# A change to a kernel

A Trainium2 kernel in Tile. Each change is traced through the code before it is run; then its result is given, and at the end why.

## The inputs

From the reference program:

~~~python
D_MODEL = 1024
BATCH = 1
SEQ = 1024
DEPTH = 1
MIX_WIDTH = D_MODEL
POOL_WIDTH = MIX_WIDTH // 2
POOL_WINDOWS = (2, 4, 8, 16)
N_POOL_GROUPS = len(POOL_WINDOWS)
POOL_GROUP_DIM = POOL_WIDTH // N_POOL_GROUPS
ATTN_WIDTH = MIX_WIDTH - POOL_WIDTH
HEAD_DIM = 64
N_ATTN_HEADS = ATTN_WIDTH // HEAD_DIM
DILATED_BRANCHES = ((128, 1), (512, 4), (2048, 16))
ATTN_BLOCK = 128
IN_WIDTH = POOL_WIDTH + 3 * ATTN_WIDTH
N_REL_BUCKETS = 32
REL_MAX_EXACT = N_REL_BUCKETS // 2
REL_MAX_DISTANCE = 2048
N_EXPERTS = 32
TOP_K = 4
D_EXPERT = D_MODEL
SWIGLU_LIMIT = 7.0
SWIGLU_ALPHA = 1.702
MOE_BLOCK = 128
PLE_DIM = 256
NORM_EPS = 1e-6
NEG_INF = -1e30
kernel_name = "hybrid_pool_dilated_attn_moe_ple"
_drawn_inputs = setup_inputs
def setup_inputs(seed: int = 0) -> dict:
    key = jax.random.key(seed)
    ks = jax.random.split(key, 24)
    f32 = jnp.float32
    nrm = lambda k, shape, s: jax.random.normal(k, shape, f32) * s
    gain = lambda k, shape: 1.0 + 0.05 * jax.random.normal(k, shape, f32)
    return {
        "x": nrm(ks[0], (BATCH, SEQ, D_MODEL), 1.0),
        "p": nrm(ks[1], (DEPTH, BATCH, SEQ, PLE_DIM), 1.0),
        "g_mix": gain(ks[2], (DEPTH, D_MODEL)),
        "w_in": nrm(ks[3], (DEPTH, D_MODEL, IN_WIDTH), D_MODEL ** -0.5),
        "w_pool": nrm(ks[4], (DEPTH, N_POOL_GROUPS, POOL_GROUP_DIM, POOL_GROUP_DIM), POOL_GROUP_DIM ** -0.5),
        "pool_scale": gain(ks[5], (DEPTH, POOL_WIDTH)),
        "rel_bias": nrm(ks[6], (N_REL_BUCKETS, N_ATTN_HEADS), 0.5),
        "w_out": nrm(ks[7], (DEPTH, MIX_WIDTH, D_MODEL), MIX_WIDTH ** -0.5),
        "g_ffn": gain(ks[8], (DEPTH, D_MODEL)),
        "w_router": nrm(ks[9], (DEPTH, D_MODEL, N_EXPERTS), D_MODEL ** -0.5),
        "b_router": nrm(ks[10], (DEPTH, N_EXPERTS), 0.01),
        "w_gate_up": nrm(ks[11], (DEPTH, N_EXPERTS, D_MODEL, 2 * D_EXPERT), D_MODEL ** -0.5),
        "b_gate_up": nrm(ks[12], (DEPTH, N_EXPERTS, 2 * D_EXPERT), 0.01),
        "w_down": nrm(ks[13], (DEPTH, N_EXPERTS, D_EXPERT, D_MODEL), D_EXPERT ** -0.5),
        "b_down": nrm(ks[14], (DEPTH, N_EXPERTS, D_MODEL), 0.01),
        "g_ple": gain(ks[15], (DEPTH, D_MODEL)),
        "w_ple_gate": nrm(ks[16], (DEPTH, D_MODEL, D_MODEL), D_MODEL ** -0.5),
        "w_ple_proj": nrm(ks[17], (DEPTH, PLE_DIM, D_MODEL), PLE_DIM ** -0.5),
        "g_final": gain(ks[18], (D_MODEL,)),
    }
def setup_inputs(seed=0):
    import zlib
    import numpy as np
    out = dict(_drawn_inputs(seed))
    spreads = {}
    factors = {'b_gate_up': 8.0, 'b_down': 8.0, 'g_ple': 7.58}
    for name, (base, spread) in spreads.items():
        noise = np.random.default_rng([zlib.crc32(name.encode()), seed]).standard_normal(out[name].shape)
        drawn = base * np.exp(spread * noise) if base else spread * noise
        out[name] = __import__('jax').numpy.asarray(drawn.astype(out[name].dtype))
    for name, factor in factors.items():
        out[name] = (out[name] * factor).astype(out[name].dtype)
    return out
~~~

## The kernel

This version passes the check below. Parts that the changes do not touch are left out, as marked.

~~~python
import math
from contextlib import ExitStack
import numpy as np
import concourse.bass as bass
import concourse.tile as tile
from concourse import mybir
from concourse.bass import ds
from concourse._compat import with_exitstack
F32 = mybir.dt.float32
F32R = mybir.dt.float32r
BF = mybir.dt.bfloat16
I32 = mybir.dt.int32
U32 = mybir.dt.uint32
AF = mybir.ActivationFunctionType
OP = mybir.AluOpType
AX = mybir.AxisListType
PSUM = bass.MemoryType.PSUM
DRAM = bass.MemoryType.DRAM
D = 1024
T = 1024
NT = T // 128
NK = D // 128
NH = 8
NE = 32
# ... lines 25 to 37 stand in the diff
MAXROWS = 128 + 32 * max(REM)
def distance_tables():
    y = np.arange(RLEN)
    dist = 1023 - y
    n = np.maximum(dist, 1).astype(np.float32)
    large = 16 + (np.log(n / np.float32(16)) / np.float32(math.log(2048 / 16)) * np.float32(16)).astype(np.int32)
    bucket = np.where(dist < 16, dist, np.minimum(large, NBUCKET - 1))
    mult = np.zeros(RLEN, np.int32)
    for window, dil in ((128, 1), (512, 4), (2048, 16)):
        mult += (dist >= 0) & (dist <= window) & (dist % dil == 0)
    onehot = np.zeros((NBUCKET, RLEN), np.float32)
    ok = mult > 0
    onehot[bucket[ok], y[ok]] = -1.0
    add = np.full((1, RLEN), BIG, np.float32)
    add[0, ok] = -np.log(mult[ok].astype(np.float64)).astype(np.float32)
    return onehot, add
def row_bc(ap_1d, n, parts=128):
    return bass.AP(tensor=ap_1d.tensor, offset=ap_1d.offset, ap=[[0, parts], [1, n]])
@with_exitstack
def layer(ctx, tc, x, p, g_mix, w_in, w_pool, pool_scale, rel_bias, w_out, g_ffn, w_router,
          b_router, w_gate_up, b_gate_up, w_down, b_down, g_ple, w_ple_gate, w_ple_proj, g_final,
          onehot, addm, out, dbg=None):
    nc = tc.nc
    pe, act, dve, pool, sp = nc.tensor, nc.scalar, nc.vector, nc.gpsimd, nc.sync
    x, p, out = x[0], p[0, 0], out[0]
    w_in, w_out, w_router = w_in[0], w_out[0], w_router[0]
    w_gate_up, b_gate_up, w_down, b_down = w_gate_up[0], b_gate_up[0], w_down[0], b_down[0]
    w_ple_gate, w_ple_proj = w_ple_gate[0], w_ple_proj[0]
    consts = ctx.enter_context(tc.tile_pool(name="consts", bufs=1, side="left"))
    dr = ctx.enter_context(tc.tile_pool(name="dr", bufs=1, space=DRAM))
    ctx.enter_context(tc.manual_schedule())
    io = consts.tile([128, 128], I32, name="io")
# ... lines 70 to 75 stand in the diff
        pe.matmul(ps, wl, xh, start=False, stop=stop)
    def split(hi, lo, src):
        act.activation(hi, src, AF.Copy)
        dve.tensor_tensor(lo, src, hi.bitcast(F32), OP.subtract)
    def rstd_of(pl, ss):
        v = pl.tile([128, 1], F32, name="rv", bufs=3)
        dve.tensor_scalar(v, ss, 1.0 / D, 1e-6, op0=OP.mult, op1=OP.add)
        s = pl.tile([128, 1], F32, name="rs", bufs=3)
# ... lines 84 to 87 left out
        dve.scalar_tensor_tensor(a, r, v, r, op0=OP.mult, op1=OP.mult)
        dve.tensor_scalar(a, a, -0.5, 1.5, op0=OP.mult, op1=OP.add)
# ... lines 90 to 115 left out
    raw, wh, wl = {}, {}, {}
    def load_w(key, src, shape):
        raw[key] = stg.tile([128, 1024], F32, name="wr", bufs=min(3, nstg))
        sp.dma_start(raw[key].rearrange("p (k c) -> p k c", k=shape[0]), src)
    def split_w(key, shape):
        h = stg.tile([128, 1024], F32R, name="wh", bufs=nstg)
        l = stg.tile([128, 1024], F32R, name="wl", bufs=nstg)
        split(h, l, raw.pop(key))
        wh[key] = h.rearrange("p (k c) -> p k c", k=shape[0])
        wl[key] = l.rearrange("p (k c) -> p k c", k=shape[0])
# ... lines 126 to 172 left out
    stg_p = tc.tile_pool(name="stg2", bufs=1, side="right", reuse_waits="tile")
# ... lines 174 to 181 left out
    pool.iota(cnt, pattern=[[1, 16]], base=1, channel_multiplier=0, allow_small_or_imprecise_dtypes=True)
# ... lines 183 to 209 left out
        for half in range(2):
# ... lines 211 to 219 left out
    def window(g):
        u = ut[g % 2]
        src, w = u, 1
        a = 0
        while w < 2 << g:
            dst = ut[2 + a % 2]
            lo = 2 * w - 1
            dve.tensor_tensor(dst[:, lo:], src[:, lo:], src[:, lo - w:16 + T - w], OP.add)
            src, w, a = dst, 2 * w, a + 1
# ... lines 229 to 235 left out
        for half in range(2):
# ... lines 237 to 240 left out
    order = [0, 1, 2, 3, 4, 8, 5, 9, 6, 10, 7, 11]
# ... lines 242 to 287 left out
    mixb_p = tc.tile_pool(name="mixb", bufs=1, side="left", reuse_waits="tile")
    mixb = mixb_p.__enter__()
    mixB = mixb.tile([128, 4, T], F32, name="mixB")
    at_p = tc.tile_pool(name="at", bufs=1, side="right", reuse_waits="tile")
    at = at_p.__enter__()
# ... lines 293 to 301 left out
    SE, LS, ET, ON = {}, {}, {}, {}
# ... lines 303 to 325 left out
    def t_unit(u):
# ... lines 327 to 330 left out
        for s in range(2):
            se = SE.pop((u, s))
            for j0 in range(0, i + 1, 4):
# ... lines 334 to 337 left out
                dst = ET[u // 2, s][:, j0:j1, (i % 2) * 128:(i % 2) * 128 + 128]
# ... lines 339 to 379 left out
        if u >= 8 and u < 32 and u % 4 == 2:
            split_wo((u - 8) // 4)
            load_wo((u - 8) // 4 + 2)
        if 1 <= u <= 32:
            t_unit(u - 1)
        if u >= 2 and u % 2 == 1 or u == 33:
            pv((u - 3) // 2)
    split_wo(6)
# ... lines 388 to 394 stand in the diff
    psC = psC_p.__enter__()
    acc = dr.tile([T + MAXROWS, D], F32, name="acc")
    h2d = dr.tile([T + MAXROWS, D], F32, name="h2d")
    gffn = f3.tile([128, D], F32, name="gffn")
    act.dma_start(gffn, row_bc(g_ffn, D))
    wrt = f3.tile([128, NK, NE], F32, name="wrt")
# ... lines 401 to 411 stand in the diff
        sp.dma_start(xr[i], x[i * 128:(i + 1) * 128, :])
        h = f3.tile([128, NK, 128], F32R, name="mh", bufs=2)
        l = f3.tile([128, NK, 128], F32R, name="ml", bufs=2)
        for n, m in ((0, mixA), (1, mixB)):
            split(h[:, 4 * n:4 * n + 4, :], l[:, 4 * n:4 * n + 4, :], m[:, :, i * 128:(i + 1) * 128])
        ms[i] = (h, l)
    def out_gemm(i):
        ps1[i] = psC.tile([128, 2, 512], F32, name="x1", bufs=2)
        h, l = ms.pop(i)
        for k in range(NK):
            t = wo[k // 2]
            for b in range(2):
                s = slice(512 * b, 512 * b + 512)
                mm3(ps1[i][:, b, :], h[:, k, :], l[:, k, :], t[:, 2 * (k % 2), s], t[:, 2 * (k % 2) + 1, s],
                    k == 0, k == NK - 1)
    def out_tail(i):
        r0 = slice(i * 128, (i + 1) * 128)
        x1 = f3.tile([128, D], F32, name="x1", bufs=2)
        dve.tensor_tensor(x1, ps1.pop(i).rearrange("p b c -> p (b c)"), xr.pop(i), OP.add)
        sp.dma_start(acc[r0, :], x1)
        y = f3.tile([128, D], F32, name="y2", bufs=2)
        ss = f3.tile([128, 1], F32, name="ss", bufs=2)
        act.activation(y, x1, AF.Square, accum_out=ss)
        r = rstd_of(f3, ss)
# ... lines 436 to 443 stand in the diff
    LG = None if dbg is None else f3.tile([128, NT, NE], F32, name="LG")
    def route(i):
        y = Y2.pop(i)
        yT = f3.tile([128, NK, 128], F32, name="yT", bufs=2)
        for b in range(2):
            t = psC.tile([128, 4, 128], F32, name="t", bufs=2)
            for k in range(4):
                pe.transpose(t[:, k, :], y[:, (4 * b + k) * 128:(4 * b + k + 1) * 128], ident)
            act.activation(yT[:, 4 * b:4 * b + 4, :], t, AF.Copy)
        lp = psC.tile([128, NE], F32, name="lp", bufs=1)
        for k in range(NK):
            pe.matmul(lp, yT[:, k, :], wrt[:, k, :], start=(k == 0), stop=(k == NK - 1))
        lg = f3.tile([128, NE], F32, name="lg", bufs=2)
        dve.tensor_tensor(lg, lp, brt, OP.add)
# ... lines 458 to 466 left out
        dve.tensor_tensor(EQ[:, i], iota32[:, None, :].to_broadcast([128, 4, NE]),
                          f8[:, :, None].to_broadcast([128, 4, NE]), OP.is_equal)
        with nc.allow_low_precision(reason="zeros and ones"):
            dve.tensor_reduce(msk[:, i, :], EQ[:, i].rearrange("p k e -> p e k"), axis=AX.X, op=OP.add)
    prep_tile(0)
    for i in range(NT):
        if i + 1 < NT:
            prep_tile(i + 1)
        out_gemm(i)
        if i:
            route(i - 1)
        out_tail(i)
# ... lines 479 to 506 stand in the diff
        pe.matmul(pp[:, i + 1:, :], ones, msk[:, i:i + 1, :].to_broadcast([128, NT - 1 - i, NE]),
                  start=False, stop=False)
    pe.matmul(pp, tri, msk, start=False, stop=True)
    pc = psC.tile([128, NE], F32, name="lp", bufs=1)
    for i in range(NT):
        pe.matmul(pc, ones, msk[:, i, :], start=(i == 0), stop=(i == NT - 1))
# ... lines 513 to 522 stand in the diff
    dve.scalar_tensor_tensor(kcol, pk, 32.0, rcol, op0=OP.mult, op1=OP.add)
    above = rt.tile([NE, NE], F32, name="above")
    dve.tensor_scalar(above, krow, kcol, None, op0=OP.is_gt)
    rank = rt.tile([NE, 1], F32, name="rank")
    dve.tensor_reduce(rank, above, axis=AX.X, op=OP.add)
    perm = rt.tile([NE, NE], F32, name="perm")
    dve.tensor_scalar(perm, rank_row, rank, None, op0=OP.is_equal)
    cntc = rt.tile([NE, 2], F32, name="cntc")
    dve.tensor_copy(cntc[:, 0:1], pcol[:NE])
# ... lines 532 to 535 left out
    order = rt.tile([1, NE], I32, name="order")
# ... lines 537 to 572 left out
    pv_ = psC.tile([128, NT, NE], F32, name="x1", bufs=2)
    pg_ = psC.tile([128, NT, NE], F32, name="x1", bufs=2)
# ... lines 575 to 582 left out
    with nc.allow_low_precision(reason="exact parts"):
        dve.tensor_copy(aux[:, :, :, 1], pcol[:, :, None].to_broadcast([128, NT, NE]))
        pool.memset(aux[:, :, :, 2], 1.0)
        g = f3.tile([128, NT, NE], F32, name="gp")
        dve.tensor_copy(g, pg_)
        for c in range(3, 6):
            dve.tensor_copy(aux[:, :, :, c], g)
            if c < 5:
                dve.tensor_tensor(g, g, aux[:, :, :, c], OP.subtract)
    if dbg is not None and "rt" in dbg:
        sp.dma_start(dbg["lg"].rearrange("(i p) e -> p i e", p=128), LG)
        sp.dma_start(dbg["rt"], place)
        sp.dma_start(dbg["order"], order)
        sp.dma_start(dbg["spill"], spill)
        sp.dma_start(dbg["h2"], h2d[:T])
# ... lines 598 to 654 stand in the diff
    for s in range(NE + 1):
        if s < NE:
            chunks += [("g", s, k) for k in range(NK)]
        if s:
            chunks += [("d", s - 1, k) for k in range(4)]
    expert = {}
    raws, parts = {}, {}
    def load_chunk(c):
        kind, s, k = chunks[c]
        if s not in expert:
            expert[s] = sp.value_load(order[0:1, s:s + 1], min_val=0, max_val=NE - 1)
        e = expert[s]
        raws[c] = wp.tile([128, 2048], F32, name="raw", bufs=5)
        if kind == "g":
            sp.dma_start(raws[c], w_gate_up[ds(e, 1), k * 128:(k + 1) * 128, :].rearrange("a p c -> p (a c)"))
# ... lines 670 to 680 stand in the diff
        oh = mo.tile([128, NT, 128 + 128 * max(REM)], BF, name="oh", bufs=1)
        for i in range(NT):
            dve.tensor_scalar(oh[:, i, :w], slots[:, :w], place[:, i, s:s + 1], None, op0=OP.is_equal)
        S[s]["oh"] = oh
        sel = mo.tile([64, 128], F32R, name="sel", bufs=4)
        dve.tensor_copy(sel, perm2[:, s:s + 1].to_broadcast([64, 128]))
        S[s]["sel"] = sel
        if REM[s]:
            sel4 = mo.tile([128, 128], F32R, name="sel4", bufs=4)
            dve.tensor_scalar(sel4, blk, perm4[:, s:s + 1], None, op0=OP.mult)
            S[s]["sel4"] = sel4
    def lists(s):
        oh = S[s].pop("oh")
        n = 1 + REM[s]
        ps = psM.tile([128, 8, 6], F32, name="m", bufs=1)
        for b in range(n):
            for i in range(NT):
                pe.matmul(ps[:, b, :], oh[:, i, 128 * b:128 * b + 128], aux[:, i, s, :],
                          start=(i == 0), stop=(i == NT - 1))
        for b in range(n):
            gate = mo.tile([128, 1], F32, name=f"gate{b}", bufs=4)
            dve.tensor_reduce(gate, ps[:, b, 3:6], axis=AX.X, op=OP.add)
            tok = mo.tile([128, 1], F32, name="tok", bufs=2)
            dve.tensor_reduce(tok, ps[:, b, 0:2], axis=AX.X, op=OP.add)
            no = mo.tile([128, 1], F32, name="no", bufs=2)
            dve.tensor_scalar(no, ps[:, b, 2:3], -1.0, 1.0, op0=OP.mult, op1=OP.add)
            idx = mo.tile([128, 1], I32, name=f"idx{b}", bufs=4)
            if b == 0:
                dve.scalar_tensor_tensor(idx, no, spare, tok, op0=OP.mult, op1=OP.add)
                xg = mo.tile([128, D], F32, name="xg", bufs=2)
                src = h2d
# ... lines 712 to 718 stand in the diff
            S[s][b] = (gate, idx, xg)
    def x_main(s, b):
        xg = S[s][0][2]
        if b == 0:
            S[s]["xh"] = mo.tile([128, NK, 128], F32R, name="xh", bufs=2)
            S[s]["xl"] = mo.tile([128, NK, 128], F32R, name="xl", bufs=2)
        t = psM.tile([128, 4, 128], F32, name="m", bufs=1)
        for k in range(4):
            pe.transpose(t[:, k, :], xg[:, (4 * b + k) * 128:(4 * b + k + 1) * 128], ident)
        split(S[s]["xh"][:, 4 * b:4 * b + 4, :], S[s]["xl"][:, 4 * b:4 * b + 4, :], t)
    def quarters(src, name):
# ... lines 730 to 736 stand in the diff
        for b in range(1, 1 + REM[s]):
            S[s]["xr", b] = quarters(S[s][b][2], "xr")
    def gu_bias(s):
        S[s]["gu"] = psM.tile([128, 4, 512], F32, name="gu", bufs=1)
# ... lines 741 to 750 stand in the diff
        for b in range(1, 1 + REM[s]):
            if k == 0:
                S[s]["gur", b] = psM.tile([128, 512], F32, name="r" if b == 1 else "d", bufs=1)
                for a in range(2):
                    pe.matmul(S[s]["gur", b], S[s]["sel4"], bgr[:, a], start=(a == 0), stop=False)
            for j in range(4):
                pe.matmul(S[s]["gur", b][32 * j:32 * j + 32, :], S[s]["xr", b][:, k, :], raw[:, :, j, :],
                          start=False, stop=(k == NK - 1))
    def swiglu(g, u, w):
        sg = mo.tile([128, 512], F32, name="sg", bufs=2)[:, :w]
        uc = mo.tile([128, w], F32, name=f"uc{w}", bufs=2)
        act.activation(sg, g, AF.Sigmoid, scale=1.702)
        act.activation(uc, u, AF.Identity, bias=1.0)
        dve.tensor_scalar(uc, uc, 8.0, -6.0, op0=OP.min, op1=OP.max)
        dve.scalar_tensor_tensor(uc, sg, c7, uc, op0=OP.min, op1=OP.mult)
        dve.scalar_tensor_tensor(uc, g, 7.0, uc, op0=OP.min, op1=OP.mult)
        return uc
    def act_main(s):
        gu = S[s]["gu"]
        S[s]["a"] = [swiglu(gu[:, f, :], gu[:, 2 + f, :], 512) for f in range(2)]
    def act_rem(s):
        for b in range(1, 1 + REM[s]):
            r = S[s]["gur", b]
            S[s]["ar", b] = swiglu(r[:, :256], r[:, 256:], 256)
    def a_main(s, f):
        if f == 0:
            S[s]["ah"] = mo.tile([128, NK, 128], F32R, name="ah", bufs=2)
            S[s]["al"] = mo.tile([128, NK, 128], F32R, name="al", bufs=2)
        t = psM.tile([128, 4, 128], F32, name="m", bufs=1)
        for k in range(4):
            pe.transpose(t[:, k, :], S[s]["a"][f][:, k * 128:(k + 1) * 128], ident)
        split(S[s]["ah"][:, 4 * f:4 * f + 4, :], S[s]["al"][:, 4 * f:4 * f + 4, :], t)
    def a_rem(s):
# ... lines 784 to 799 stand in the diff
        if REM[s] and kp == 0:
            S[s]["dr"] = psM.tile([128, 2, 256], F32, name="r", bufs=1)
            for a in range(2):
                pe.matmul(S[s]["dr"][:, :REM[s], :], S[s]["sel4"],
                          bdr[:, a:a + 1, :].to_broadcast([128, REM[s], 256]), start=(a == 0), stop=False)
        for b in range(1, 1 + REM[s]):
            for kk in range(2):
                k = 2 * kp + kk
                for j in range(4):
                    pe.matmul(S[s]["dr"][32 * j:32 * j + 32, b - 1, :], S[s]["atr", b][:, k, :],
                              raw[:, kk, 256 * j:256 * j + 256], start=False,
                              stop=(k == NK - 1 and b == REM[s]))
    def add_rows(dst, idx, src):
        pool.indirect_dma_start(out=dst, out_offset=bass.IndirectOffsetOnAxis(ap=idx[:, :1], axis=0),
                                in_=src, in_offset=None, compute_op=OP.add)
    def y_out(s):
        gate, idx, _ = S[s][0]
        y = mo.tile([128, D], F32, name="y", bufs=2)
        act.activation(y, S[s]["d"].rearrange("p b c -> p (b c)"), AF.Copy, scale=gate)
# ... lines 819 to 879 stand in the diff
            nb = nc.values_load(spill[0:1, ds(i, 1)], min_val=0, max_val=T // 128)
            with tc.For_i(0, nb, 1):
                e = sp.value_load(order[0:1, ds(i, 1)], min_val=0, max_val=NE - 1)
                col = mo.tile([128, NT], F32, name="col", bufs=1)
                dve.tensor_tensor(col[:, :, None], place[:, :, ds(i, 1)],
                                  base[:, None, ds(i, 1)].to_broadcast([128, NT, 1]), OP.subtract)
                dve.tensor_scalar(base[:, ds(i, 1)], base[:, ds(i, 1)], 128.0, None, op0=OP.add)
                ax = mo.tile([128, NT, 6], BF, name="ax", bufs=1)
                dve.tensor_copy(ax[:, :, None, :], aux[:, :, ds(i, 1), :])
                sel = mo.tile([64, 128], F32R, name="sel", bufs=4)
                dve.tensor_copy(sel, perm2[:, ds(i, 1)].to_broadcast([64, 128]))
                oh = mo.tile([128, NT, 128], BF, name="oh", bufs=1)
                for t in range(NT):
                    dve.tensor_scalar(oh[:, t, :], slots[:, :128], col[:, t:t + 1], None, op0=OP.is_equal)
# ... lines 894 to 903 left out
                dve.scalar_tensor_tensor(idx, no, spare, tok, op0=OP.mult, op1=OP.add)
                xg = mo.tile([128, D], F32, name="xg", bufs=2)
                pool.indirect_dma_start(out=xg, out_offset=None, in_=h2d,
                                        in_offset=bass.IndirectOffsetOnAxis(ap=idx[:, :1], axis=0))
                def turned(src):
                    d = mo.tile([128, NK, 128], F32, name="xh", bufs=2)
                    for b in range(2):
                        t4 = psM.tile([128, 4, 128], F32, name="m", bufs=1)
                        for k in range(4):
                            pe.transpose(t4[:, k, :], src(4 * b + k), ident)
                        act.activation(d[:, 4 * b:4 * b + 4, :], t4, AF.Copy)
                    return d
                xT = turned(lambda k: xg[:, k * 128:(k + 1) * 128])
                gu = psM.tile([128, 4, 512], F32, name="gu", bufs=1)
# ... lines 918 to 947 stand in the diff
    psT_p = tc.tile_pool(name="psT", bufs=1, space=PSUM, reuse_waits="tile")
    psT = psT_p.__enter__()
    gple = tl.tile([128, D], F32, name="gple")
    act.dma_start(gple, row_bc(g_ple, D))
    gfin = tl.tile([128, D], F32, name="gfin")
    act.dma_start(gfin, row_bc(g_final, D))
    pgh = tl.tile([128, NK, D], F32R, name="pgh")
    pgl = tl.tile([128, NK, D], F32R, name="pgl")
    pjh = tl.tile([128, 2, D], F32R, name="pjh")
    pjl = tl.tile([128, 2, D], F32R, name="pjl")
    def load_tail(src, n, hi, lo):
        for k in range(n):
            raw = tl.tile([128, D], F32, name="praw", bufs=3)
            sp.dma_start(raw, src[k * 128:(k + 1) * 128, :])
# ... lines 962 to 973 left out
        dve.tensor_scalar(n, v.bitcast(I32), 1, None, op0=OP.arith_shift_right)
# ... lines 975 to 984 left out
        act.activation(dst, src, AF.Square, accum_out=ss)
        dve.scalar_tensor_tensor(dst, src, rsqrt(ss), gain, op0=OP.mult, op1=OP.mult)
# ... lines 987 to 1034 left out
def kernel(**inputs):
# ... lines 1036 to 1040 left out
    args = [nc.dram_tensor(n, a.shape, mybir.dt.from_np(a.dtype), kind="ExternalInput").ap()
            for n, a in arrays.items()]
    args.append(nc.dram_tensor("out_0", (1, T, D), F32, kind="ExternalOutput").ap())
# ... lines 1044 to 1047 left out
~~~

## The check

Each version is built for the chip and then run in the instruction-level simulator with its race detector on. The run must end, and the outputs must be finite and agree with the reference within bounds. A version can fail by a data race, a semaphore race, a deadlock, NaN or inf, wrong values, a read of memory that it has not written, or a refusal by the build. The simulator fills memory that was never written with NaN and refuses most reads of bytes that still belong to an earlier tile. Tile gives a tile its slot at its first write; tiles of one tag take their slots in the order in which the code first writes them, while other ready work may be reordered; a deadlock over slots is found when the kernel is built. The race detector takes semaphore waits and drains, with what follows from them, as order. Queue order serves between TensorE's matmuls and transposes, except in the row-tile case below; on another engine it does not order a compute instruction's write after an earlier compute instruction's read, whatever the distance. It also counts as data races, when nothing orders them, two engines on one PSUM bank and 32-partition quadrant, reads included; two matmuls from different row tiles of one tiling mode into one bank and quadrant; and two Pool instructions in which different Q7 cores both read or both write the same 16 partitions, the cores being counted from each operand's start partition. A wait on an engine's compute instruction covers its earlier compute instructions. Most reads of SBUF or PSUM bytes last written under another tensor's name are refused, padding included.

## Change 1, to the kernel above

~~~diff
--- before.py
+++ after.py
@@ -25,13 +25,13 @@
 NBUCKET = 32
 RLEN = 1152
 BIG = 1e30
-RANKS_2, RANKS_1 = 3, 20
+RANKS_2, RANKS_1 = 1, 18
 def processing_order():
     big, small = list(range(RANKS_1)), list(range(RANKS_1, NE))
     order = []
     for s in range(NE):
-        take_big = len(big) * (NE - s) >= 0 and (s * RANKS_1 // NE < (s + 1) * RANKS_1 // NE)
-        order.append(big.pop(0) if take_big else small.pop(0))
+        more = (s + 1) * RANKS_1 // NE > s * RANKS_1 // NE
+        order.append(big.pop(0) if more else small.pop(0))
     return order
 RANK = processing_order()
 REM = [2 if r < RANKS_2 else 1 if r < RANKS_1 else 0 for r in RANK]
@@ -70,6 +70,8 @@
     pool.iota(io, pattern=[[1, 128]], base=0, channel_multiplier=-1)
     ident = consts.tile([128, 128], F32, name="ident")
     dve.tensor_scalar(ident, io, 0.0, None, op0=OP.is_equal)
+    iota32 = consts.tile([128, NE], F32, name="iota32")
+    pool.iota(iota32, pattern=[[1, NE]], base=0, channel_multiplier=0, allow_small_or_imprecise_dtypes=True)
     def mm3(ps, wh, wl, xh, xl, start, stop):
         pe.matmul(ps, wh, xh, start=start, stop=False)
         pe.matmul(ps, wh, xl, start=False, stop=False)
@@ -388,7 +390,8 @@
     split_wo(7)
     for q in (psB_p, at_p, v_p):
         q.__exit__(None, None, None)
-    rt_p = tc.tile_pool(name="rt", bufs=1, side="left")
+    rt_p = tc.tile_pool(name="rt", bufs=1, side="right", reuse_waits="tile")
+    rt = rt_p.__enter__()
     f3_p = tc.tile_pool(name="f3", bufs=1, side="right", reuse_waits="tile")
     f3 = f3_p.__enter__()
     psC_p = tc.tile_pool(name="psC", bufs=1, space=PSUM, reuse_waits="tile")
@@ -401,11 +404,84 @@
     act.dma_start(wrt, w_router.rearrange("(k p) e -> p k e", p=128))
     brt = f3.tile([128, NE], F32, name="brt")
     act.dma_start(brt, row_bc(b_router, NE))
-    zero = f3.tile([MAXROWS // 2, D], F32, name="zero")
+    zero = f3.tile([128, D], F32, name="x1", bufs=2)[:MAXROWS // 2]
     pool.memset(zero, 0.0)
     for t in (acc, h2d):
         for a in range(2):
             act.dma_start(t[T + a * (MAXROWS // 2):T + (a + 1) * (MAXROWS // 2), :], zero)
+    tri = rt.tile([128, 128], BF, name="tri")
+    dve.tensor_scalar(tri, io, 0.0, None, op0=OP.is_gt)
+    ones = rt.tile([128, 128], BF, name="ones")
+    dve.memset(ones, 1.0)
+    zb = rt.tile([128, 1, NE], BF, name="zb")
+    dve.memset(zb, 0.0)
+    pcol = rt.tile([128, 1], F32, name="pcol")
+    pool.iota(pcol, pattern=[[0, 1]], base=0, channel_multiplier=1, allow_small_or_imprecise_dtypes=True)
+    rank_row = rt.tile([NE, NE], F32, name="rank_row")
+    base = rt.tile([128, NE], F32, name="base")
+    for s in range(NE):
+        pool.memset(rank_row[:, s:s + 1], float(RANK[s]))
+        pool.memset(base[:, s:s + 1], float(128 + 32 * REM[s]))
+    ev = rt.tile([NE, 128], F32, name="ev")
+    rep2 = rt.tile([NE, 64], F32, name="rep2")
+    rep4 = rt.tile([NE, 128], F32, name="rep4")
+    pool.iota(ev, pattern=[[0, 4], [1, 32]], base=0, channel_multiplier=-1, allow_small_or_imprecise_dtypes=True)
+    dve.tensor_scalar(rep2, ev[:, :64], 0.0, None, op0=OP.is_equal)
+    ev4 = rt.tile([NE, 128], F32, name="ev4")
+    pool.iota(ev4, pattern=[[1, 32], [0, 4]], base=0, channel_multiplier=-1, allow_small_or_imprecise_dtypes=True)
+    dve.tensor_scalar(rep4, ev4, 0.0, None, op0=OP.is_equal)
+    rrow = rt.tile([NE, NE], F32, name="rrow")
+    dve.tensor_scalar(rrow, iota32[:NE], -1.0, 31.0, op0=OP.mult, op1=OP.add)
+    rcol = rt.tile([NE, 1], F32, name="rcol")
+    dve.tensor_scalar(rcol, pcol[:NE], -1.0, 31.0, op0=OP.mult, op1=OP.add)
+    slots = rt.tile([128, 128 + 128 * max(REM)], BF, name="slots")
+    pool.iota(slots[:, :128], pattern=[[1, 128]], base=0, channel_multiplier=0,
+              allow_small_or_imprecise_dtypes=True)
+    for n in range(max(REM)):
+        pool.iota(slots[:, 128 + 128 * n:256 + 128 * n], pattern=[[0, 4], [1, 32]], base=128 + 32 * n,
+                  channel_multiplier=0, allow_small_or_imprecise_dtypes=True)
+    spare = rt.tile([128, 1], F32, name="spare")
+    dve.tensor_scalar(spare, pcol, float(T), None, op0=OP.add)
+    blk = rt.tile([128, 128], F32, name="blk")
+    quart = rt.tile([128, 1], F32, name="quart")
+    sparer = rt.tile([128, max(REM)], F32, name="sparer")
+    bt = rt.tile([128, 128], I32, name="bt")
+    pool.iota(bt, pattern=[[0, 128]], base=0, channel_multiplier=1)
+    qa = rt.tile([128, 128], I32, name="qa")
+    dve.tensor_scalar(qa, bt, 3, None, op0=OP.bitwise_and)
+    qi = rt.tile([128, 1], I32, name="qi")
+    dve.tensor_scalar(qi, bt[:, 0:1], 5, None, op0=OP.arith_shift_right)
+    dve.tensor_copy(quart, qi)
+    dve.tensor_scalar(qi, bt[:, 0:1], 31, None, op0=OP.bitwise_and)
+    for n in range(max(REM)):
+        dve.tensor_copy(sparer[:, n:n + 1], qi)
+        dve.tensor_scalar(sparer[:, n:n + 1], sparer[:, n:n + 1], float(T + 128 + 32 * n), None, op0=OP.add)
+    pool.iota(bt, pattern=[[1, 4], [0, 32]], base=0, channel_multiplier=0)
+    dve.tensor_tensor(blk, qa, bt, OP.is_equal)
+    c7 = rt.tile([128, 1], F32, name="c7")
+    dve.memset(c7, 7.0)
+    act.activation(c7, c7, AF.Sigmoid, scale=1.702)
+    bgu = rt.tile([64, 2, D], F32R, name="bgu")
+    bdn = rt.tile([64, D], F32R, name="bdn")
+    for n in range(3):
+        dst = bgu[:, n] if n < 2 else bdn
+        src = b_gate_up[:, n * D:(n + 1) * D] if n < 2 else b_down
+        b0 = f3.tile([128, D], F32, name="y2", bufs=2)[:64]
+        act.dma_start(b0[:NE], src)
+        act.dma_start(b0[NE:], src)
+        act.activation(dst, b0, AF.Copy)
+        dve.tensor_tensor(dst[NE:], b0[NE:], dst[NE:].bitcast(F32), OP.subtract)
+    bgu = bgu.rearrange("p a c -> p (a c)")
+    bgr = rt.tile([128, 2, 512], F32R, name="bgr")
+    bdr = rt.tile([128, 2, 256], F32R, name="bdr")
+    b0 = f3.tile([128, D], F32, name="y2", bufs=2)
+    for n in range(2):
+        act.dma_start(b0[:, 256 * n:256 * n + 256],
+                      bass.AP(tensor=b_gate_up.tensor, offset=b_gate_up.offset + n * D,
+                              ap=[[2 * D, NE], [256, 4], [1, 256]]))
+    act.dma_start(b0[:, 512:768], b_down.rearrange("e (j c) -> (e j) c", c=256))
+    split(bgr[:, 0], bgr[:, 1], b0[:, :512])
+    split(bdr[:, 0], bdr[:, 1], b0[:, 512:768])
     xr, ms, ps1, Y2 = {}, {}, {}, {}
     def prep_tile(i):
         xr[i] = f3.tile([128, D], F32, name="xr", bufs=2)
@@ -436,8 +512,6 @@
         dve.scalar_tensor_tensor(y, x1, r, gffn, op0=OP.mult, op1=OP.mult)
         sp.dma_start(h2d[r0, :], y)
         Y2[i] = y
-    iota32 = consts.tile([128, NE], F32, name="iota32")
-    pool.iota(iota32, pattern=[[1, NE]], base=0, channel_multiplier=0, allow_small_or_imprecise_dtypes=True)
     V4 = f3.tile([128, NT, 4], F32, name="V4")
     EQ = f3.tile([128, NT, 4, NE], F32, name="EQ")
     msk = f3.tile([128, NT, NE], BF, name="msk")
@@ -479,28 +553,8 @@
     route(NT - 1)
     for q in (mixb_p, qk_p, mixa_p):
         q.__exit__(None, None, None)
-    rt = rt_p.__enter__()
-    tri = rt.tile([128, 128], BF, name="tri")
-    dve.tensor_scalar(tri, io, 0.0, None, op0=OP.is_gt)
-    ones = rt.tile([128, 128], BF, name="ones")
-    dve.memset(ones, 1.0)
-    zb = rt.tile([128, 1, NE], BF, name="zb")
-    dve.memset(zb, 0.0)
-    pcol = rt.tile([128, 1], F32, name="pcol")
-    pool.iota(pcol, pattern=[[0, 1]], base=0, channel_multiplier=1, allow_small_or_imprecise_dtypes=True)
-    rank_row = rt.tile([NE, NE], F32, name="rank_row")
-    base = rt.tile([128, NE], F32, name="base")
-    for s in range(NE):
-        pool.memset(rank_row[:, s:s + 1], float(RANK[s]))
-        pool.memset(base[:, s:s + 1], float(128 + 32 * REM[s]))
-    ev = rt.tile([NE, 128], F32, name="ev")
-    rep2 = rt.tile([NE, 64], F32, name="rep2")
-    rep4 = rt.tile([NE, 128], F32, name="rep4")
-    pool.iota(ev, pattern=[[0, 4], [1, 32]], base=0, channel_multiplier=-1, allow_small_or_imprecise_dtypes=True)
-    dve.tensor_scalar(rep2, ev[:, :64], 0.0, None, op0=OP.is_equal)
-    ev4 = rt.tile([NE, 128], F32, name="ev4")
-    pool.iota(ev4, pattern=[[1, 32], [0, 4]], base=0, channel_multiplier=-1, allow_small_or_imprecise_dtypes=True)
-    dve.tensor_scalar(rep4, ev4, 0.0, None, op0=OP.is_equal)
+    mo_p = tc.tile_pool(name="mo", bufs=1, side="left", reuse_waits="tile")
+    mo = mo_p.__enter__()
     pp = psC.tile([128, NT, NE], F32, name="x1", bufs=2)
     pe.matmul(pp, ones, zb.to_broadcast([128, NT, NE]), start=True, stop=False)
     for i in range(NT - 1):
@@ -513,10 +567,6 @@
     pk = psC.tile([NE, 1], F32, name="pk", bufs=1)
     for i in range(NT):
         pe.matmul(pk, msk[:, i, :], ones[:, :1], start=(i == 0), stop=(i == NT - 1))
-    rrow = rt.tile([NE, NE], F32, name="rrow")
-    dve.tensor_scalar(rrow, iota32[:NE], -1.0, 31.0, op0=OP.mult, op1=OP.add)
-    rcol = rt.tile([NE, 1], F32, name="rcol")
-    dve.tensor_scalar(rcol, pcol[:NE], -1.0, 31.0, op0=OP.mult, op1=OP.add)
     krow = rt.tile([NE, NE], F32, name="krow")
     dve.scalar_tensor_tensor(krow, pc[:NE], 32.0, rrow, op0=OP.mult, op1=OP.add)
     kcol = rt.tile([NE, 1], F32, name="kcol")
@@ -598,57 +648,10 @@
         sp.dma_start(dbg["x1"], acc[:T])
     for q in (psC_p, f3_p):
         q.__exit__(None, None, None)
-    mo_p = tc.tile_pool(name="mo", bufs=1, side="left", reuse_waits="tile")
-    mo = mo_p.__enter__()
     wp_p = tc.tile_pool(name="wp", bufs=1, side="right", reuse_waits="tile")
     wp = wp_p.__enter__()
     psM_p = tc.tile_pool(name="psM", bufs=1, space=PSUM, reuse_waits="tile")
     psM = psM_p.__enter__()
-    slots = mo.tile([128, 128 + 128 * max(REM)], BF, name="slots")
-    pool.iota(slots[:, :128], pattern=[[1, 128]], base=0, channel_multiplier=0,
-              allow_small_or_imprecise_dtypes=True)
-    for n in range(max(REM)):
-        pool.iota(slots[:, 128 + 128 * n:256 + 128 * n], pattern=[[0, 4], [1, 32]], base=128 + 32 * n,
-                  channel_multiplier=0, allow_small_or_imprecise_dtypes=True)
-    spare = mo.tile([128, 1], F32, name="spare")
-    dve.tensor_scalar(spare, pcol, float(T), None, op0=OP.add)
-    blk = mo.tile([128, 128], F32, name="blk")
-    quart = mo.tile([128, 1], F32, name="quart")
-    sparer = mo.tile([128, max(REM)], F32, name="sparer")
-    bt = mo.tile([128, 128], I32, name="bt")
-    pool.iota(bt, pattern=[[0, 128]], base=0, channel_multiplier=1)
-    qa = mo.tile([128, 128], I32, name="qa")
-    dve.tensor_scalar(qa, bt, 3, None, op0=OP.bitwise_and)
-    qi = mo.tile([128, 1], I32, name="qi")
-    dve.tensor_scalar(qi, bt[:, 0:1], 5, None, op0=OP.arith_shift_right)
-    dve.tensor_copy(quart, qi)
-    dve.tensor_scalar(qi, bt[:, 0:1], 31, None, op0=OP.bitwise_and)
-    for n in range(max(REM)):
-        dve.tensor_copy(sparer[:, n:n + 1], qi)
-        dve.tensor_scalar(sparer[:, n:n + 1], sparer[:, n:n + 1], float(T + 128 + 32 * n), None, op0=OP.add)
-    pool.iota(bt, pattern=[[1, 4], [0, 32]], base=0, channel_multiplier=0)
-    dve.tensor_tensor(blk, qa, bt, OP.is_equal)
-    c7 = mo.tile([128, 1], F32, name="c7")
-    dve.memset(c7, 7.0)
-    act.activation(c7, c7, AF.Sigmoid, scale=1.702)
-    bgu = mo.tile([64, 2 * D], F32R, name="bgu")
-    bdn = mo.tile([64, D], F32R, name="bdn")
-    for n, (dst, src, w) in enumerate(((bgu, b_gate_up, 2 * D), (bdn, b_down, D))):
-        b0 = wp.tile([64, w], F32, name="raw", bufs=5)
-        act.dma_start(b0[:NE], src)
-        act.dma_start(b0[NE:], src)
-        act.activation(dst, b0, AF.Copy)
-        dve.tensor_tensor(dst[NE:], b0[NE:], dst[NE:].bitcast(F32), OP.subtract)
-    bgr = mo.tile([128, 2, 512], F32R, name="bgr")
-    bdr = mo.tile([128, 2, 256], F32R, name="bdr")
-    b0 = wp.tile([128, 2, 256], F32, name="raw", bufs=5)
-    for e4_ in range(2):
-        act.dma_start(b0[:, e4_, :], bass.AP(tensor=b_gate_up.tensor, offset=b_gate_up.offset + e4_ * D,
-                                             ap=[[2 * D, NE], [256, 4], [1, 256]]))
-    split(bgr[:, 0], bgr[:, 1], b0.rearrange("p a c -> p (a c)"))
-    b0 = wp.tile([128, 256], F32, name="raw", bufs=5)
-    act.dma_start(b0, b_down.rearrange("e (j c) -> (e j) c", c=256))
-    split(bdr[:, 0], bdr[:, 1], b0)
     acc4 = acc.rearrange("r (j c) -> (r j) c", c=256)
     h2d4 = h2d.rearrange("r (j c) -> (r j) c", c=256)
     chunks = []
@@ -670,11 +673,12 @@
         else:
             sp.dma_start(raws[c].rearrange("p (k c) -> p k c", k=2),
                          w_down[ds(e, 1), k * 256:(k + 1) * 256, :].rearrange("a (k p) c -> p (a k) c", p=128))
-    def split_chunk(c):
-        h = wp.tile([128, 2048], F32R, name="wh", bufs=3)
-        l = wp.tile([128, 2048], F32R, name="wl", bufs=3)
-        split(h, l, raws[c])
-        parts[c] = (h, l)
+    def split_half(n):
+        c, half = divmod(n, 2)
+        h = wp.tile([128, 1024], F32R, name="wh", bufs=7)
+        l = wp.tile([128, 1024], F32R, name="wl", bufs=7)
+        split(h, l, raws[c][:, 1024 * half:1024 * half + 1024])
+        parts[n] = (h, l)
     S = [dict() for _ in range(NE)]
     def onehots(s):
         w = 128 + 128 * REM[s]
@@ -712,7 +716,7 @@
             else:
                 dve.scalar_tensor_tensor(tok, no, sparer[:, b - 1:b], tok, op0=OP.mult, op1=OP.add)
                 dve.scalar_tensor_tensor(idx, tok, 4.0, quart, op0=OP.mult, op1=OP.add)
-                xg = mo.tile([128, 256], F32, name="xgr", bufs=4)
+                xg = mo.tile([128, 256], F32, name="xgr", bufs=3)
                 src = h2d4
             pool.indirect_dma_start(out=xg, out_offset=None, in_=src,
                                     in_offset=bass.IndirectOffsetOnAxis(ap=idx[:, :1], axis=0))
@@ -730,7 +734,7 @@
         t = psM.tile([128, 2, 4, 32], F32, name="m", bufs=1)
         for c in range(2):
             pe.transpose(t[:, c].rearrange("p j t -> p (j t)"), src[:, 128 * c:128 * c + 128], ident)
-        d = mo.tile([128, 4, 2, 32], F32, name=name, bufs=4)
+        d = mo.tile([128, 4, 2, 32], F32, name=name, bufs=3)
         act.activation(d.rearrange("p j c t -> p c j t"), t, AF.Copy)
         return d.rearrange("p j c t -> p (j c) t")
     def x_rem(s):
@@ -741,10 +745,10 @@
         for b in range(4):
             pe.matmul(S[s]["gu"][:, b, :], S[s]["sel"], bgu[:, 512 * b:512 * b + 512], start=True, stop=False)
     def gu_chunk(s, k, c):
-        h, l = parts[c]
         xh, xl = S[s]["xh"], S[s]["xl"]
         for b in range(4):
-            w = slice(512 * b, 512 * b + 512)
+            h, l = parts[2 * c + b // 2]
+            w = slice(512 * (b % 2), 512 * (b % 2) + 512)
             mm3(S[s]["gu"][:, b, :], xh[:, k, :], xl[:, k, :], h[:, w], l[:, w], False, k == NK - 1)
     def gu_rem(s, k, c):
         raw = raws[c].rearrange("p (g j c) -> p g j c", g=2, j=4)
@@ -784,16 +788,16 @@
         for b in range(1, 1 + REM[s]):
             S[s]["atr", b] = quarters(S[s]["ar", b], "atr")
     def down_chunk(s, kp, c):
-        h, l = (w.rearrange("p (k c) -> p k c", k=2) for w in parts[c])
         if kp == 0:
             S[s]["d"] = psM.tile([128, 2, 512], F32, name="d", bufs=1)
             for b in range(2):
                 pe.matmul(S[s]["d"][:, b, :], S[s]["sel"], bdn[:, 512 * b:512 * b + 512], start=True, stop=False)
         for kk in range(2):
             k = 2 * kp + kk
+            h, l = parts[2 * c + kk]
             for b in range(2):
                 w = slice(512 * b, 512 * b + 512)
-                mm3(S[s]["d"][:, b, :], S[s]["ah"][:, k, :], S[s]["al"][:, k, :], h[:, kk, w], l[:, kk, w],
+                mm3(S[s]["d"][:, b, :], S[s]["ah"][:, k, :], S[s]["al"][:, k, :], h[:, w], l[:, w],
                     False, k == NK - 1)
     def down_rem(s, kp, c):
         raw = raws[c].rearrange("p (k c) -> p k c", k=2)
@@ -819,61 +823,13 @@
         add_rows(acc, idx, y)
         for b in range(1, 1 + REM[s]):
             gate, idx, _ = S[s][b]
-            y = mo.tile([128, 256], F32, name="yr", bufs=3)
+            y = mo.tile([128, 256], F32, name="yr", bufs=2)
             act.activation(y, S[s]["dr"][:, b - 1, :], AF.Copy, scale=gate)
             add_rows(acc4, idx, y)
         S[s].clear()
-    LOADS, SPLITS = 4, 2
+    LOADS, SPLITS = 4, 5
     for c in range(LOADS):
         load_chunk(c)
-    onehots(0)
-    lists(0)
-    for c in range(SPLITS):
-        split_chunk(c)
-    for b in range(2):
-        x_main(0, b)
-    x_rem(0)
-    onehots(1)
-    lists(1)
-    for c, (kind, s, k) in enumerate(chunks):
-        if c + LOADS < len(chunks):
-            load_chunk(c + LOADS)
-        if c + SPLITS < len(chunks):
-            split_chunk(c + SPLITS)
-        if kind == "g":
-            if k == 0:
-                gu_bias(s)
-            gu_chunk(s, k, c)
-            if k == 0 and s > 1:
-                y_out(s - 2)
-            gu_rem(s, k, c)
-            if s + 1 < NE:
-                if k in (1, 3):
-                    x_main(s + 1, k // 2)
-                if k == 4:
-                    x_rem(s + 1)
-            if s + 2 < NE:
-                if k == 4:
-                    onehots(s + 2)
-                if k == 6:
-                    lists(s + 2)
-            if k == NK - 1:
-                act_main(s)
-                act_rem(s)
-        else:
-            down_chunk(s, k, c)
-            down_rem(s, k, c)
-            if s + 1 < NE:
-                if k in (1, 2):
-                    a_main(s + 1, k - 1)
-                if k == 3:
-                    a_rem(s + 1)
-        if kind == "g" and k == NK - 1 and s == 0:
-            for f in range(2):
-                a_main(0, f)
-            a_rem(0)
-        if kind == "d" and k == 3 and s >= NE - 2:
-            y_out(s)
     total = nc.values_load(spill[0:1, NE:NE + 1], min_val=0, max_val=4 * T // 128 + NE)
     with tc.If(total > 0):
         with tc.For_i(0, NE, 1) as i:
@@ -918,30 +874,80 @@
                 for b in range(4):
                     pe.matmul(gu[:, b, :], sel, bgu[:, 512 * b:512 * b + 512], start=True, stop=False)
                 for k in range(NK):
-                    raw = wp.tile([128, 2048], F32, name="raw", bufs=5)
-                    sp.dma_start(raw, w_gate_up[ds(e, 1), k * 128:(k + 1) * 128, :].rearrange("a p c -> p (a c)"))
-                    for b in range(4):
-                        pe.matmul(gu[:, b, :], xT[:, k, :], raw[:, 512 * b:512 * b + 512],
-                                  start=False, stop=(k == NK - 1))
+                    for f in range(2):
+                        raw = mo.tile([128, D], F32, name="y", bufs=2)
+                        sp.dma_start(raw, w_gate_up[ds(e, 1), k * 128:(k + 1) * 128, f * D:(f + 1) * D]
+                                     .rearrange("a p c -> p (a c)"))
+                        for b in range(2):
+                            pe.matmul(gu[:, 2 * f + b, :], xT[:, k, :], raw[:, 512 * b:512 * b + 512],
+                                      start=False, stop=(k == NK - 1))
                 a = [swiglu(gu[:, f, :], gu[:, 2 + f, :], 512) for f in range(2)]
                 aT = turned(lambda k: a[k // 4][:, (k % 4) * 128:(k % 4) * 128 + 128])
                 dn = psM.tile([128, 2, 512], F32, name="d", bufs=1)
                 for b in range(2):
                     pe.matmul(dn[:, b, :], sel, bdn[:, 512 * b:512 * b + 512], start=True, stop=False)
-                for kp in range(4):
-                    raw = wp.tile([128, 2048], F32, name="raw", bufs=5)
-                    sp.dma_start(raw.rearrange("p (k c) -> p k c", k=2),
-                                 w_down[ds(e, 1), kp * 256:(kp + 1) * 256, :]
-                                 .rearrange("a (k p) c -> p (a k) c", p=128))
-                    for kk in range(2):
-                        k = 2 * kp + kk
-                        for b in range(2):
-                            pe.matmul(dn[:, b, :], aT[:, k, :], raw[:, 1024 * kk + 512 * b:1024 * kk + 512 * b + 512],
-                                      start=False, stop=(k == NK - 1))
+                for k in range(NK):
+                    raw = mo.tile([128, D], F32, name="y", bufs=2)
+                    sp.dma_start(raw, w_down[ds(e, 1), k * 128:(k + 1) * 128, :].rearrange("a p c -> p (a c)"))
+                    for b in range(2):
+                        pe.matmul(dn[:, b, :], aT[:, k, :], raw[:, 512 * b:512 * b + 512],
+                                  start=False, stop=(k == NK - 1))
                 y = mo.tile([128, D], F32, name="y", bufs=2)
                 act.activation(y, dn.rearrange("p b c -> p (b c)"), AF.Copy, scale=gate)
                 add_rows(acc, idx, y)
-    for q in (psM_p, wp_p, mo_p, rt_p):
+    onehots(0)
+    lists(0)
+    for n in range(SPLITS):
+        split_half(n)
+    for b in range(2):
+        x_main(0, b)
+    x_rem(0)
+    onehots(1)
+    lists(1)
+    for c, (kind, s, k) in enumerate(chunks):
+        if c + LOADS < len(chunks):
+            load_chunk(c + LOADS)
+        for n in range(2 * c + SPLITS, 2 * c + SPLITS + 2):
+            if n < 2 * len(chunks):
+                split_half(n)
+        if kind == "g":
+            if k == 0:
+                gu_bias(s)
+            gu_chunk(s, k, c)
+            if k == 0 and s > 1:
+                y_out(s - 2)
+            gu_rem(s, k, c)
+            if s + 1 < NE:
+                if k in (1, 3):
+                    x_main(s + 1, k // 2)
+                if k == 4:
+                    x_rem(s + 1)
+            if s + 2 < NE:
+                if k == 4:
+                    onehots(s + 2)
+                if k == 6:
+                    lists(s + 2)
+            if k == NK - 1:
+                act_main(s)
+                act_rem(s)
+        else:
+            down_chunk(s, k, c)
+            if k == 1:
+                down_rem(s, 0, c - 1)
+            if k:
+                down_rem(s, k, c)
+            if s + 1 < NE:
+                if k in (1, 2):
+                    a_main(s + 1, k - 1)
+                if k == 3:
+                    a_rem(s + 1)
+        if kind == "g" and k == NK - 1 and s == 0:
+            for f in range(2):
+                a_main(0, f)
+            a_rem(0)
+        if kind == "d" and k == 3 and s >= NE - 2:
+            y_out(s)
+    for q in (psM_p, wp_p, rt_p, mo_p):
         q.__exit__(None, None, None)
     tl_p = tc.tile_pool(name="tl", bufs=1, side="left", reuse_waits="tile")
     tl = tl_p.__enter__()
~~~

### Trace

1. Hunks in order.
 - `RANKS_2, RANKS_1` become 1 and 18, and the order rule is rewritten.
 - `iota32` moves up in `consts`.
 - `rt` opens early, on the right side, under `f3`.
 - `zero` becomes a slice of the `f3` tag `x1`. The constants, `slots`, `blk`, `c7` and the bias tiles move into `rt`, with staging in the `f3` tag `y2`.
 - `mo` opens before the counting matmuls.
 - `split_chunk` becomes `split_half`, with `wh`/`wl` of [128,1024] and 7 slots each.
 - `xgr`, `xr` and `atr` go from 4 slots to 3, and `yr` from 3 to 2.
 - `gu_chunk` and `down_chunk` index halves.
 - The spill loop moves before the main loop and stages weights in the `mo` tag `y`.
 - `down_rem(s, 0, ...)` is delayed to k == 1.
 - The pool exit order changes.

2. Ranks. `more` is true 18 times over 32 slots, because 18*(s+1)//32 climbs from 0 to 18. So `big` gives 18 entries and `small` 14, with neither popped empty. Slot 0 gives 18//32 = 0, which is small; slot 1 gives 36//32 = 1, which is big. `max(REM)` stays 2, so MAXROWS = 192 and `zero` has 96 rows; two DMAs cover rows T to T+191. Capacities shrink, but `base` holds 128 + 32*REM and the spill loop takes the rest. The lines computing `spill` are left out.

3. Do the moved constants have writers before their readers? `io` precedes `tri`; `pcol` precedes `rcol` and `spare`; `iota32` precedes `rrow`. `bt` is rewritten by the second iota after `qa` and `qi` read it, and Tile tracks that WAR. For biases, both `act.dma_start` calls fill 64 rows of `b0`. The subtraction reads `b0[NE:]` and `dst[NE:]` and writes `dst[NE:]`, all starting at partition 32, hence one quadrant. The last `b0` has columns 0:768 written and only those read. Pool instructions here all start at partition 0, so each core keeps its own partitions.

4. Do borrowed `f3` tags jam? `x1` is taken once by `zero`, and its DMAs are emitted before any `out_tail`. `y2` is taken four times, each tile read to the end before the second one after it. The loop then has `Y2[i-1]` popped by `route(i-1)` before `out_tail(i)`. Two slots suffice.

5. Halves. At c the code emits halves 2c+5 and 2c+6, then reads 2c and 2c+1. Trip c=0: halves 0..4 exist and 5, 6 follow, filling 7 slots. At c=1, halves 7 and 8 reuse slots of 0 and 1, whose readers were emitted at c=0. Half 2c+6 reads `raws[c+3]`, loaded one trip earlier. The guard `n < 2 * len(chunks)` ends it. For gate/up, b=0,1 use the first 1024 columns and b=2,3 the second; for down, half kk is row block kk. Indexing agrees.

6. Raw slots: does the delayed remainder outlive its slot? There are 5 slots. At c, `load_chunk(c + LOADS)` may need the slot of chunk c-1, because chunks c to c+3 can hold the other four. On a "d" chunk with k=1, `down_rem(s, 0, c - 1)` reads that tile later in the code. The release depends on every accessor, so a load into that slot must wait for this PE read; it cannot overwrite. Is there a cycle? The PE read needs `raws[c-1]`, `sel4`, `bdr`, `atr` from the previous "d" phase, and PSUM tag `r` freed by `act_rem(s+1)`. Ahead of it on PE is `down_chunk(c)`, needing halves split from loaded chunks. The ACT/DVE splits beside it read chunks c+2 and c+3, also loaded. Nothing needs chunk c+4. SP stalls and PE proceeds. At k=2 the load can take the slot of chunk c-1 (k=1), already read. It is a stall unless scheduling refuses later readers; the printed lines show no such rule.

7. Reduced slots. `xr`: `x_rem(s+1)` at k=4 overlaps `xr` of s, read through k=7. The worst case is at most 2+1 = 3, since only one slot has REM 2. `xgr`: `lists(s+2)` at k=6 follows `x_rem(s+1)` at k=4, so at most 2 are live. `atr`: `a_rem(s+1)` follows `down_rem(s, 3, ...)`. `yr`: each tile is written, then added. All fit.

8. PSUM `r` and `d`. `y_out(s-2)` is emitted before `gu_rem(s)` takes `r`/`d`. `act_rem(s)` precedes `down_chunk(s-1)`, and the delayed `dr` still follows both. The start on `dr` stays at kp == 0, which still comes first among the `down_rem` calls.

9. Spill loop first. Weights go through `y` as [128,1024]; f selects columns f*D, and gu bank 2f+b matches columns 1024f+512b. In down, one tile per k covers rows k*128. Two slots rotate, each tile read straight away. Adds to `acc` commute up to rounding and are ordered through the tensor. `expert[0]` is a `value_load` taken before the If and used after it; its register stays live across the loops. No printed line rewrites it.

10. Space, main phase, per partition.
 - `wp`: 40960 + 28672 + 28672 = 98304.
 - `mo`: 6144 oh, 4096 sels, about 896 small tiles, 8192 xg, 3072 xgr, 16384 xh/xl, 3072 xr, 10240 sg/uc, 16384 ah/al, 3072 atr, 8192 y, 2048 yr, 128 col/ax = 81920.
 - `rt`: biases 18432, other moved constants about 5280, later ranking tiles about 5120 = 28832.
 - `consts`: at least 1152.
 The sum is about 210208 against about 208 KiB. Slack is about 2.8 KB, less whatever the left-out lines allocate. Against the former layout `wp` grows 8192 and the slot cuts return 4096, so growth is about 4 KiB. The total cannot be closed.

11. Pool order. The right side exits wp then rt, the left exits mo; both are stacks.

12. Weighing. No certain fault was found. The riskiest access is the delayed read of `raws[c-1]` after `load_chunk(c + LOADS)`, closed by release-on-all-accessors and by PE needing nothing from that load. Remaining risks are a slot refusal there and the thin SBUF margin. The forecast is a pass.

Verdict before the run: it passes the check (chance of passing: 64 in 100).

### Result

The version passed the check.

## Why change 1 passed

A near version deadlocked:

~~~text
DeadlockException: Deadlock detected!
Tile raw_4168 (needed by I-4065, BassTileConditionalBlock from kernel.py::834) is waiting for a slot of tag 'raw' (without tag= or offset=, a tile's tag is its name) of pool 'wp' (bufs=5); only 4 of that tag's slots are held (by raw_4043, raw_4045, raw_4047, raw_4049), but this control-flow block can't start until as many are free as its body uses.
If the tiles on a line above must be live at the same time, raise bufs= for their tag or give some of them another tag.
  line 1052, in kernel: with tile.TileContext(nc) as tc:
~~~

From that version to this one:

~~~diff
--- before.py
+++ after.py
@@ -875,9 +875,11 @@
                     pe.matmul(gu[:, b, :], sel, bgu[:, 512 * b:512 * b + 512], start=True, stop=False)
                 for k in range(NK):
-                    raw = wp.tile([128, 2048], F32, name="raw", bufs=5)
-                    sp.dma_start(raw, w_gate_up[ds(e, 1), k * 128:(k + 1) * 128, :].rearrange("a p c -> p (a c)"))
-                    for b in range(4):
-                        pe.matmul(gu[:, b, :], xT[:, k, :], raw[:, 512 * b:512 * b + 512],
-                                  start=False, stop=(k == NK - 1))
+                    for f in range(2):
+                        raw = mo.tile([128, D], F32, name="y", bufs=2)
+                        sp.dma_start(raw, w_gate_up[ds(e, 1), k * 128:(k + 1) * 128, f * D:(f + 1) * D]
+                                     .rearrange("a p c -> p (a c)"))
+                        for b in range(2):
+                            pe.matmul(gu[:, 2 * f + b, :], xT[:, k, :], raw[:, 512 * b:512 * b + 512],
+                                      start=False, stop=(k == NK - 1))
                 a = [swiglu(gu[:, f, :], gu[:, 2 + f, :], 512) for f in range(2)]
                 aT = turned(lambda k: a[k // 4][:, (k % 4) * 128:(k % 4) * 128 + 128])
@@ -885,14 +887,10 @@
                 for b in range(2):
                     pe.matmul(dn[:, b, :], sel, bdn[:, 512 * b:512 * b + 512], start=True, stop=False)
-                for kp in range(4):
-                    raw = wp.tile([128, 2048], F32, name="raw", bufs=5)
-                    sp.dma_start(raw.rearrange("p (k c) -> p k c", k=2),
-                                 w_down[ds(e, 1), kp * 256:(kp + 1) * 256, :]
-                                 .rearrange("a (k p) c -> p (a k) c", p=128))
-                    for kk in range(2):
-                        k = 2 * kp + kk
-                        for b in range(2):
-                            pe.matmul(dn[:, b, :], aT[:, k, :], raw[:, 1024 * kk + 512 * b:1024 * kk + 512 * b + 512],
-                                      start=False, stop=(k == NK - 1))
+                for k in range(NK):
+                    raw = mo.tile([128, D], F32, name="y", bufs=2)
+                    sp.dma_start(raw, w_down[ds(e, 1), k * 128:(k + 1) * 128, :].rearrange("a p c -> p (a c)"))
+                    for b in range(2):
+                        pe.matmul(dn[:, b, :], aT[:, k, :], raw[:, 512 * b:512 * b + 512],
+                                  start=False, stop=(k == NK - 1))
                 y = mo.tile([128, D], F32, name="y", bufs=2)
                 act.activation(y, dn.rearrange("p b c -> p (b c)"), AF.Copy, scale=gate)
~~~

The riskiest move puts the spill block, `with tc.If(total > 0):`, ahead of the main loop but after `load_chunk(c)` has run for `LOADS` = 4 chunks. Those four `raws` tiles sit in the five-slot `raw` tag of `wp`. All four are gate/up chunks of slot 0, where `REM` is 0, so their only readers are the `split_half` calls; these all come after the block, so no `raw` slot is released before it.

The rule that decides comes from the message: a control-flow block "can't start until as many are free as its body uses". The near version staged spill weights with `raw = wp.tile([128, 2048], F32, name="raw", bufs=5)`. Four slots were held, by `raw_4043` to `raw_4049`, so the block I-4065 waited on tiles whose readers stood behind it. The one free slot was too few. The build stopped there, so no program reached a chip.

The line that keeps this version right is `raw = mo.tile([128, D], F32, name="y", bufs=2)`. The other writer of tag `y` outside the block is `y_out`, first called in the main loop, so both slots are free when the block starts. The other tags that the block's printed lines share with the main loop (`sel`, `oh`, `xg`, `xh`, `sg`, `uc512`, `m`, `gu`, `d`) are free too, because `onehots(0)`, `lists(0)`, `x_main` and the main loop now follow it.

The trace in hindsight. The verdict rested on the whole list. Step 9 noted that spill weights go through `y` in two slots, but never asked which slots are held when the block starts, so the real risk was not closed; step 12 named the delayed read of `raws[c-1]` as riskiest instead.

Recounted: halves 2c+5 and 2c+6 over 7 slots, `xr` 3, `wp` 98304, `mo` 81920.

The result settles step 6's doubt about a load written ahead of the slot's last reader, and step 10's margin. Step 10's 5120 for ranking tiles rested on left-out lines.

To carry over. When a control-flow block moves ahead of a pipelined loop, list for each tag its body takes the tiles already written whose last reader comes after the block; the body's slots must be free before it starts.
